# A change to a kernel

A Trainium2 kernel in raw Bass. Each change is traced through the code before it is run; then its result is given, and at the end why.

## The inputs

From the reference program:

~~~python
D_MODEL = 1024
BATCH = 1
SEQ = 512
DEPTH = 2
N_META = 16
S5_WIDTH = 512
S5_GROUP = 16
S5_GROUPS = S5_WIDTH // S5_GROUP
S5_STATE = 64
DT_MIN = 1e-3
DT_MAX = 1e-1
LRU_WIDTH = 512
LRU_HEADS = 8
LRU_HEAD_DIM = LRU_WIDTH // LRU_HEADS
CONV_WIDTH = 4
LRU_C = 8.0
N_BRANCH = 2
D_IN = S5_WIDTH + 2 * LRU_WIDTH + N_BRANCH * D_MODEL
DENSE_FF = 3 * D_MODEL
N_EXPERTS = 8
TOP_K = 2
EXPERT_FF = 3 * D_MODEL // 2
MOE_BLOCK = 256
N_DENSE = (DEPTH + 1) // 2
N_MOE = DEPTH // 2
EPS = 1e-6
kernel_name = "hybrid_s5_rglru_gated_moe_trunk"
~~~

The reference program's inputs, by name, type and shape:

~~~text
x: float32 [1, 512, 1024]
meta_tokens: float32 [16, 1024]
mix_norm: float32 [2, 1024]
w_in: float32 [2, 1024, 3584]
merge_bias: float32 [2, 2048]
s5_lambda_re: float32 [2, 32, 64]
s5_lambda_im: float32 [2, 32, 64]
s5_log_dt: float32 [2, 32]
s5_b_re: float32 [2, 32, 64, 16]
s5_b_im: float32 [2, 32, 64, 16]
s5_c_re: float32 [2, 32, 16, 64]
s5_c_im: float32 [2, 32, 16, 64]
s5_d: float32 [2, 512]
s5_w_glu: float32 [2, 512, 512]
s5_b_glu: float32 [2, 512]
s5_w_proj: float32 [2, 512, 1024]
lru_conv_w: float32 [2, 4, 512]
lru_conv_b: float32 [2, 512]
lru_w_rgate: float32 [2, 8, 64, 64]
lru_b_rgate: float32 [2, 512]
lru_w_igate: float32 [2, 8, 64, 64]
lru_b_igate: float32 [2, 512]
lru_lambda: float32 [2, 512]
lru_w_proj: float32 [2, 512, 1024]
w_out: float32 [2, 1024, 1024]
ffn_norm: float32 [2, 1024]
dense_w_gate: float32 [1, 1024, 3072]
dense_w_up: float32 [1, 1024, 3072]
dense_w_down: float32 [1, 3072, 1024]
router_w: float32 [1, 1024, 8]
router_b: float32 [1, 8]
moe_w_gate: float32 [1, 8, 1024, 1536]
moe_w_up: float32 [1, 8, 1024, 1536]
moe_w_down: float32 [1, 8, 1536, 1024]
final_norm: float32 [1024]
~~~

## The kernel

This version passes the check below. Parts that the changes do not touch are left out, as marked.

~~~python
from contextlib import ExitStack
import concourse.bass as bass
from concourse import mybir
F32 = mybir.dt.float32
F32R = mybir.dt.float32r
ALU = mybir.AluOpType
ACT = mybir.ActivationFunctionType
AX_X = mybir.AxisListType.X
P = 128
D = 1024
DK = D // P
META = 16
T = 512 + META
TH = T // 2
LAYERS = 2
W5 = 512
MT = W5 // P
GROUPS, GC, GS = 32, 16, 64
L = P // GC
NC = T // L
GB = 4
NB = GROUPS // GB
PADW = (2 * L - 1) * GC
SP2 = LAYERS * GROUPS
FF = 1536
FT = FF // P
# ... lines 27 to 32 stand in the diff
RING = 3
U_IN = 28
U_GLU = 2
U_MIX = U_IN + U_GLU + 8 + 8
U_FF = 3 * FT
STEP = 6
UNITS = LAYERS * U_MIX + (2 + EXPERTS) * U_FF
# ... lines 40 to 50 stand in the diff
        def region(nbytes):
            start = cursor[0]
            cursor[0] += (nbytes + 31) // 32 * 32
            return start
        def place(name, shape, dt=F32, at=None):
            n = 4
            for s in shape[1:]:
                n *= s
            if at is None:
                start = region(n)
            else:
                start = at[0]
                at[0] += (n + 31) // 32 * 32
                assert at[0] <= at[1], name
            return nc.alloc_sbuf_tensor_at(name, shape, dt, offset=start)
# ... lines 66 to 68 left out
        def sem(name):
            return ctx.enter_context(nc.semaphore(name))
        H = shared(4 * 2 * DK * T)
        h = H()
# ... lines 73 to 78 stand in the diff
        wh = [place(f"wh{i}", [P, UNIT], F32R) for i in range(RING)]
        wl = [place(f"wl{i}", [P, UNIT], F32R) for i in range(RING)]
        FFR = shared(4 * 2 * FT * T)
        f = FFR()
# ... lines 83 to 110 left out
        by = place("by", [P, GB, GC], at=f)
# ... lines 112 to 116 left out
        LR = shared(4 * (14 * T + T + 3 + 8))
# ... lines 118 to 122 left out
        th = place("th", [P, 2, T], at=f)
        xpad = place("xpad", [P, T + 3], at=f)
        uperm = place("uperm", [P, MT, L, NC], at=[LR()[0] + 4 * 8 * T, LR()[1]])
# ... lines 126 to 137 stand in the diff
        ys = place("ys", [P, 2, GB, NC])
        rs = place("rs", [P, T], at=[LR()[0] + 4 * 8 * T, LR()[1]])
        cols = place("cols", [P, NCOL])
# ... lines 141 to 151 left out
        ones = place("ones", [P, P])
        ident = place("ident", [P, P])
# ... lines 154 to 156 left out
        lg = place("lg", [P, TB, EXPERTS])
        cmp1 = place("cmp1", [P, TB, EXPERTS, EXPERTS], at=[UU()[0], UU()[1]])
        cmp2 = place("cmp2", [P, TB, EXPERTS, EXPERTS], at=[UU()[0] + 4 * TB * 64, UU()[1]])
        rank = place("rank", [P, TB, EXPERTS])
# ... lines 161 to 167 stand in the diff
        raw_landed = [sem(f"raw_landed{i}") for i in range(RING)]
        hi_ready = [sem(f"hi_ready{i}") for i in range(RING)]
        lo_ready = [sem(f"lo_ready{i}") for i in range(RING)]
        unit_done = [sem(f"unit_done{i}") for i in range(RING)]
        acc_free = [sem(f"acc_free{i}") for i in range(2)]
        x_landed, small_landed = sem("x_landed"), sem("small_landed")
        const_ready = sem("const_ready")
        hs_ready, sq_ready, ss_ready, rms_ready = sem("hs_ready"), sem("sq_ready"), sem("ss_ready"), sem("rms_ready")
        hn_ready, xh_ready, xl_ready = sem("hn_ready"), sem("xh_ready"), sem("xl_ready")
# ... lines 177 to 183 left out
        gates_ready = sem("gates_ready")
        pb_landed = [sem("pb_landed0"), sem("pb_landed1")]
        wg_landed = sem("wg_landed")
        m1t_ready, tab_ready, c_ready = sem("m1t_ready"), sem("tab_ready"), sem("c_ready")
        p1_done, p2_done, p3_done = sem("p1_done"), sem("p2_done"), sem("p3_done")
        m_act, m_dve, m2_ready, rot_ready = sem("m_act"), sem("m_dve"), sem("m2_ready"), sem("rot_ready")
        ys_ready, y_out, y_in = sem("ys_ready"), [sem("y_out0"), sem("y_out1")], sem("y_in")
        y1_ready, y1h_ready, y1l_ready = sem("y1_ready"), sem("y1h_ready"), sem("y1l_ready")
# ... lines 192 to 202 stand in the diff
        def use(u, more=0):
            return u % RING, u // RING + more
        def halves(x):
# ... lines 206 to 212 left out
        ff_u = [U_MIX, 2 * U_MIX + 2 * U_FF]
        ff_acc = [ACC_MIX, 2 * ACC_MIX + 2 * ACC_FF]
        ff_e0 = [0, 2]
        ff_n = [2, EXPERTS]
        hs_at_norm = [0, 8, 24, 32, 96]
        def slot_of(k):
            return divmod(k - 4, 3) if k >= 4 else (None, None)
        KIND = [("u", m) for m in range(MT)]
# ... lines 221 to 224 left out
        def _(sp):
            sp.dma_start(cols[:, :], cols_d).then_inc(small_landed, 16)
            for m in range(DK):
                sp.dma_start(hs[:, m, :], xT[:, m, :]).then_inc(x_landed, 16)
            for u in range(RING):
                sp.dma_start(raw[u][:, :], W[u, :, :]).then_inc(raw_landed[u], 16)
            with sp.Fori(1, UNITS // RING) as it:
                for s in range(RING):
                    sp.wait_ge(lo_ready[s], it)
                    sp.dma_start(raw[s][:, :], W[it * RING + s, :, :]).then_inc(raw_landed[s], 16)
            for u in range(UNITS // RING * RING, UNITS):
# ... lines 236 to 245 stand in the diff
            chain = [0]
            def link(ins):
                chain[0] += 1
                ins.then_inc(pool_chain, 1)
                pool.wait_ge(pool_chain, chain[0])
            def tt(out, a, b, op):
                link(g.tensor_tensor(out, a, b, op))
# ... lines 253 to 307 left out
            for k in range(1, 7):
                ar, ai = sqr[:, k - 1, :], sqi[:, k - 1, :]
                tt(t1, ar, ar, ALU.mult)
                tt(t2, ai, ai, ALU.mult)
                tt(t3, ar, ai, ALU.mult)
                tt(sqr[:, k, :], t1, t2, ALU.subtract)
# ... lines 314 to 319 stand in the diff
                for b in range(2):
                    pool.dma_start(pbuf[:, b, :, :], s5m[l, b, :, :, :]).then_inc(pb_landed[b], 16)
                link(g.memset(m1t[:, :, L * GC:PADW], 0.0))
# ... lines 323 to 325 left out
                for b in range(NB):
# ... lines 327 to 366 left out
                    for i in range(1, 7):
# ... lines 368 to 378 left out
                        last = g.tensor_tensor(sinT[:, :, k:k + n], z2, z4, ALU.add)
                        if i < 6:
                            link(last)
# ... lines 382 to 390 stand in the diff
            chain = [0]
            def link(ins):
                chain[0] += 1
                ins.then_inc(act_chain, 1)
                act.wait_ge(act_chain, chain[0])
            def split_hi(u, more=0):
                if isinstance(u, int) and isinstance(more, int) and u + RING * more >= UNITS:
                    return
                s, n = use(u, more)
                act.wait_ge(raw_landed[s], n * 16 + 16)
                if u >= RING:
                    act.wait_ge(unit_done[s], n)
                a.activation(wh[s][:, :], raw[s][:, :], ACT.Copy).then_inc(hi_ready[s], 1)
            def arrived(u, more=0):
                s, n = use(u, more)
                act.wait_ge(unit_done[s], n + 1)
            def norm(i):
                for m in range(DK):
                    if i == 0:
                        act.wait_ge(x_landed, 16 * DK)
                    else:
                        act.wait_ge(hs_ready, hs_at_norm[i] - DK + m + 1)
                    a.activation(hn[:, m, :], hs[:, m, :], ACT.Square).then_inc(sq_ready, 1)
# ... lines 414 to 420 stand in the diff
                    a.activation(xh[:, m, :], hn[:, m, :], ACT.Copy).then_inc(xh_ready, 1)
            def lru_pair(l, q):
                n = l * 2 + q
# ... lines 424 to 560 left out
            def down(u0, e, last):
                more = e * (U_FF // RING)
                for j in range(FT):
                    if not (last and j >= FT - 2):
                        split_hi(u0 + 2 * FT + j + 2, more)
# ... lines 566 to 580 left out
            for l in range(LAYERS):
                if l:
                    for m in range(DK):
                        act.wait_ge(hs_ready, hs_at_norm[2] - DK + m + 1)
                    act.dma_start(hs_d, hs[:, :, :]).then_inc(hs_saved, 16)
# ... lines 586 to 607 stand in the diff
            chain = [0]
            def link(ins):
                chain[0] += 1
                ins.then_inc(dve_chain, 1)
                dve.wait_ge(dve_chain, chain[0])
            def tt(out, a, b, op):
                return v.tensor_tensor(out, a, b, op)
            def split_lo(u, more=0):
                if isinstance(u, int) and isinstance(more, int) and u + RING * more >= UNITS:
                    return
                s, n = use(u, more)
                dve.wait_ge(hi_ready[s], n + 1)
                tt(wl[s][:, :], raw[s][:, :], wh[s][:, :].bitcast(F32), ALU.subtract).then_inc(lo_ready[s], 1)
            def arrived(u, more=0):
# ... lines 622 to 644 stand in the diff
                w = lambda k: col("conv_w", l, 4 * k + m)
                if n == 0:
                    dve.wait_ge(c_ready, 1)
                dve.wait_ge(acc_free[0], mix_acc[l] + 2 + m + 1)
                link(v.tensor_scalar(xc[:, m, :], xpad[:, 0:T], w(0), col("conv_b", l, m), ALU.mult, ALU.add))
                for k in range(1, 4):
                    last = v.scalar_tensor_tensor(out=xc[:, m, :], in0=xpad[:, k:k + T], scalar=w(k),
# ... lines 652 to 775 left out
            def expert(l, u0, e, e_all):
                with dve.Fori(0, 2 * FT // STEP) as it:
                    more = e * (U_FF // RING) + it * (STEP // RING)
                    for i in range(STEP // 2):
# ... lines 780 to 782 left out
                        split_lo(u + 3, more)
                        arrived(u + 1, more)
                        uses = e * ACC_FF + it * (STEP // 2) + (i + ff_acc[l] + 1)
# ... lines 786 to 795 stand in the diff
            def down(l, u0, e, e_all, last):
                more = e * (U_FF // RING)
                for j in range(FT):
# ... lines 799 to 859 left out
            for l in range(LAYERS):
                if l:
                    norm(2)
                    mixer(1)
                    norm(3)
                    k = slice(0, TOK)
# ... lines 866 to 872 stand in the diff
                    tt(cmp1[k], other, mine, ALU.is_gt)
                    link(tt(cmp2[k], other, mine, ALU.is_equal))
# ... lines 875 to 880 stand in the diff
                    link(v.reduce_max(v2[k], gtmp[k], AX_X))
                    tt(v2[k], v2[k], v1[k], ALU.subtract).then_inc(d_ready, 1)
                    dve.wait_ge(ex_ready, 1)
# ... lines 884 to 902 stand in the diff
            def free(s, n):
                if not isinstance(n, int) or n > 0:
                    pe.wait_ge(acc_free[s], n)
            def unit(u, jobs, more=0):
                s, n = use(u, more)
                pe.wait_ge(lo_ready[s], n + 1)
                for k, a, hi, lo, first, last in jobs:
                    w_hi, w_lo = (x[s][:, k * P:(k + 1) * P] for x in (wh, wl))
# ... lines 911 to 916 left out
            def norm(i):
                if i == 0:
                    pe.wait_ge(const_ready, 1)
                for m in range(DK):
                    pe.wait_ge(sq_ready, i * DK + m + 1)
                    for b in range(2):
                        ins = mm(side[:, b, 0:TH], ones[:, :], hn[:, m, b * TH:(b + 1) * TH],
                                 start=m == 0, stop=m == DK - 1)
                ins.then_inc(ss_ready, 1)
# ... lines 926 to 1016 left out
            def down(l, u0, e, e_all):
                more = e * (U_FF // RING)
                for q in range(FT // 3):
                    tiles = [(2 * q + i, k) for i in range(2) for k in range(FT)]
                    for j in range(3):
                        jobs = []
                        for p, (m, k) in enumerate(tiles[8 * j:8 * j + 8]):
                            jobs.append((p, m % 2, fh[:, k, :], fl[:, k, :], k == 0, k == FT - 1))
                        pe.wait_ge(fl_ready, e_all * FT + (8 if q == 0 and j == 0 else FT))
                        for m, k in tiles[8 * j:8 * j + 8]:
                            if k == 0:
                                free(m % 2, e * ACC_FF + (ff_acc[l] + FT + q))
                        unit(u0 + 2 * FT + 3 * q + j, jobs, more)
# ... lines 1030 to 1032 left out
            for l in range(LAYERS):
                if l:
                    norm(2)
# ... lines 1036 to 1054 stand in the diff
                    down(l, ff_u[l], e, e + ff_e0[l])
# ... lines 1056 to 1065 stand in the diff
    return DK * (1, 4)[l]
def xl_mix_end(l):
    return xh_at_mix(l) + DK
def layout(inputs):
    import numpy as np
    a = {k: np.asarray(v) for k, v in inputs.items()}
    arrays = {}
    x = np.concatenate([a["meta_tokens"], a["x"][0]], axis=0)
    tiles = lambda v: np.moveaxis(v.reshape(-1, P, *v.shape[1:]), 0, 1)
    arrays["xT"] = tiles(x.T)
    W = np.empty((UNITS, P, UNIT), np.float32)
    at = [0]
# ... lines 1078 to 1086 left out
        put(np.stack([g, u], axis=1).reshape(-1, P, P))
# ... lines 1088 to 1104 left out
                ffn(a["moe_w_gate"][0, e], a["moe_w_up"][0, e], a["moe_w_down"][0, e])
    assert at[0] == UNITS
    arrays["W"] = W
# ... lines 1108 to 1115 stand in the diff
    cols[:, c:c + LAYERS * n] = np.tile(a["s5_d"].reshape(SP2, GC).T, (L, 1))
    arrays["cols"] = cols
    lam = [np.tile(a[k].reshape(SP2, GS).T, (2, 1)) for k in ("s5_lambda_re", "s5_lambda_im")]
# ... lines 1119 to 1123 left out
    m = np.stack(both, axis=2).reshape(LAYERS, P, 4, NB, GB * GC)
    arrays["s5m"] = m.transpose(0, 3, 1, 2, 4)
    wr, wi = (a[k].reshape(LAYERS, MT, P, LRU_WB).transpose(0, 2, 1, 3) for k in ("lru_w_rgate", "lru_w_igate"))
# ... lines 1127 to 1132 stand in the diff
    from concourse import bacc
    from concourse.bass_utils import run_bass_kernel_spmd
# ... lines 1135 to 1144 stand in the diff
~~~

## The check

Each version is built for the chip and then run in the instruction-level simulator with its race detector on. The run must end, and the outputs must be finite and agree with the reference within bounds. A version can fail by a data race, a semaphore race, a deadlock, NaN or inf, wrong values, a read of memory that it has not written, or a refusal by the build. The simulator fills memory that was never written with NaN and refuses most reads of bytes that still belong to an earlier tile.

## Change 1, to the kernel above

~~~diff
--- before.py
+++ after.py
@@ -27,6 +27,13 @@
 EXPERTS = 8
 TOK = 88
 TB = T // TOK
+S = 216
+SH = S // 2
+QMAX = -(-T // S) - 1
+EXTRA = 2 * T // S
+SLOTS = (EXPERTS + EXTRA) * S
+ZROWS = 8
+U32 = mybir.dt.uint32
 EPS = 1e-6
 LRU_C = 8.0
 UNIT = 8 * P
@@ -40,11 +47,11 @@
 ACC_MIX, ACC_FF = 28, 16
 COLS, _at = {}, 0
 for _name, _n in (("mix_norm", 8), ("ffn_norm", 8), ("merge_bias", 16), ("conv_w", 16), ("conv_b", 4),
-                  ("b_r", 4), ("b_i", 4), ("lam", 4), ("b_glu", 4), ("s5_d", 32), ("final_norm", 4)):
+                  ("b_r", 4), ("b_i", 4), ("lam", 4), ("b_glu", 4), ("s5_d", 32)):
     COLS[_name] = (_at, _n)
     _at += LAYERS * _n
 NCOL = _at
-def build(nc, xT, W, cols_d, s5p, s5m, wg, rw, rb, out, hs_d, u_d, y_d, g_d):
+def build(nc, xT, W, cols_d, s5p, s5m, wg, rw, rb, fg, out, hs_d, u_d, y_d, xg_d, yg_d):
     ctx = ExitStack()
     with ctx:
         cursor = [16512]
@@ -73,6 +80,7 @@
         hs = place("hs", [P, DK, T], at=h)
         hn = place("hn", [P, DK, T], at=h)
         gates = place("gates", [P, 2 * DK, T], at=H())
+        xh_at = cursor[0]
         xh = place("xh", [P, DK, T], F32R)
         xl = place("xl", [P, DK, T], F32R)
         raw = [place(f"raw{i}", [P, UNIT]) for i in range(RING)]
@@ -126,12 +134,12 @@
         f = LR()
         gt = place("gt", [P, 2, T], at=f)
         ft = place("ft", [P, 2, T], at=f)
-        gbc = place("gbc", [P, EXPERTS, T], at=f)
+        f = [LR()[0] + 4 * 12 * T, LR()[1]]
+        zero = place("zero", [P, D], at=f)
         f = LR()
         pp = {n: place("p_" + n, [P, SP2], at=f) for n in
               ("lr", "li", "ldt", "dt", "ang", "k", "red", "red2", "sin", "cos", "mag", "num", "den",
                "rden", "t1", "t2", "t3")}
-        tri = place("tri", [P, EXPERTS, EXPERTS], at=f)
         UU = shared(4 * GROUPS * NC)
         uu = place("uu", [P, GROUPS, NC], at=UU())
         yt = place("yt", [P, MT, L, NC], at=UU())
@@ -161,7 +169,52 @@
         gate = place("gate", [P, TB, EXPERTS])
         gtmp = place("gtmp", [P, TB, EXPERTS])
         v1, v2, ex, g1, g2 = (place(n, [P, TB]) for n in ("v1", "v2", "ex", "g1", "g2"))
-        gT = place("gT", [EXPERTS, T], at=LR())
+        idx = place("idx", [P, 2, TB], U32)
+        tab = place("tab", [P, EXTRA + 1], U32)
+        ssq = place("ssq", [P, TB])
+        f = [xh_at, xh_at + 4 * 2 * DK * T]
+        hn_tok = place("hn_tok", [TOK, TB, D], at=f)
+        f = [xh_at, xh_at + 4 * 2 * DK * T]
+        xgh = place("xgh", [P, DK, S], F32R, at=f)
+        xgl = place("xgl", [P, DK, S], F32R, at=f)
+        f = FFR()
+        fgh = place("fgh", [P, FT, S], F32R, at=f)
+        fgl = place("fgl", [P, FT, S], F32R, at=f)
+        hs_tok = place("hs_tok", [TOK, TB, D], at=f)
+        gmb = place("gmb", [TOK, D], at=f)
+        f = LR()
+        tri = place("tri", [P, EXPERTS, EXPERTS], at=f)
+        tris = place("tris", [P, TOK], at=f)
+        sel1 = place("sel1", [P, TB, EXPERTS], at=f)
+        sel2 = place("sel2", [P, TB, EXPERTS], at=f)
+        mask = place("mask", [P, TB, EXPERTS], at=f)
+        off = place("off", [P, TB + 1, EXPERTS], at=f)
+        pos = place("pos", [P, TB, EXPERTS], at=f)
+        qq = place("qq", [P, TB, EXPERTS], at=f)
+        big = place("big", [P, TB, EXPERTS], at=f)
+        slot = place("slot", [P, TB, EXPERTS], at=f)
+        ev, oneE, extra, incl, ebase, xtmp = (place(n, [P, EXPERTS], at=f) for n in
+                                              ("ev", "oneE", "extra", "incl", "ebase", "xtmp"))
+        iv = place("iv", [P, EXTRA], at=f)
+        oneI = place("oneI", [P, EXTRA], at=f)
+        in1 = place("in1", [P, EXTRA, EXPERTS], at=f)
+        in2 = place("in2", [P, EXTRA, EXPERTS], at=f)
+        tabf = place("tabf", [P, EXTRA + 1], at=f)
+        sf = place("sf", [P, 2, TB], at=f)
+        f = [LR()[0] + 4 * 3 * T, LR()[1]]
+        gx = place("gx", [P, S], at=f)
+        fx = place("fx", [P, S], at=f)
+        xt = place("xt", [SH, 2, D], at=f)
+        f = H()
+        f[0] += 4 * DK * T
+        y_t = place("y_t", [P, DK, S], at=f)
+        ytok = place("ytok", [SH, 2, D], at=f)
+        f = H()
+        ya = place("ya", [TOK, 2, D], at=f)
+        yb = place("yb", [TOK, 2, D], at=f)
+        f = [xh_at, xh_at + 4 * 2 * DK * T]
+        ot = place("ot", [TOK, 2, D], at=f)
+        sqt = place("sqt", [TOK, D], at=f)
         assert cursor[0] <= nc.sbuf_usable_end
         acc = ctx.enter_context(nc.psum_tensor("acc", [P, 2, 2, 512], F32))
         side = ctx.enter_context(nc.psum_tensor("side", [P, 4, 512], F32))
@@ -192,11 +245,19 @@
         sg_ready, y2_ready, y2h_ready, y2l_ready = sem("sg_ready"), sem("y2_ready"), sem("y2h_ready"), sem("y2l_ready")
         mg_ready = sem("mg_ready")
         g_ready, f_ready, fh_ready, fl_ready = sem("g_ready"), sem("f_ready"), sem("fh_ready"), sem("fl_ready")
-        lg_done, gate_ready, gT_done, gT_ready, g_out, g_in, ex_ready, d_ready = (
-            sem(n) for n in ("lg_done", "gate_ready", "gT_done", "gT_ready", "g_out", "g_in", "ex_ready", "d_ready"))
+        lg_done, ex_ready, d_ready, mask_ready, pos_done, slot_ready, tab_ready2 = (
+            sem(n) for n in ("lg_done", "ex_ready", "d_ready", "mask_ready", "pos_done", "slot_ready", "table_ready"))
+        zero_set, zeroed, tok_done, hn_tok_ready, hs_tok_ready, scattered, gm_landed = (
+            sem(n) for n in ("zero_set", "zeroed", "tok_done", "hn_tok_ready", "hs_tok_ready", "scattered", "gm_landed"))
+        xt_landed, xt_read, xgh_ready, xgl_ready = (sem(n) for n in ("xt_landed", "xt_read", "xgh_ready", "xgl_ready"))
+        fx_ready, fgh_ready, fgl_ready = sem("fx_ready"), sem("fgh_ready"), sem("fgl_ready")
+        y_tr, ytok_ready, y_stored, tail_free = sem("y_tr"), sem("ytok_ready"), sem("y_stored"), sem("tail_free")
+        ya_in, sum_ready, rms2_ready, sq2_ready, ot_ready = (
+            [sem("ya_in0"), sem("ya_in1")], sem("sum_ready"), sem("rms2_ready"), sem("sq2_ready"), sem("ot_ready"))
         out_done = sem("out_done")
         act_chain, dve_chain, pool_chain = sem("act_chain"), sem("dve_chain"), sem("pool_chain")
         block = ctx.enter_context(nc.Block())
+        ZDMAS = -(-SLOTS // P)
         def col(name, layer, tile):
             at, n = COLS[name]
             return cols[:, at + layer * n + tile:at + layer * n + tile + 1]
@@ -236,10 +297,21 @@
                 s, n = use(u)
                 sp.wait_ge(lo_ready[s], n)
                 sp.dma_start(raw[s][:, :], W[u, :, :]).then_inc(raw_landed[s], 16)
-            for m in range(DK):
-                sp.wait_ge(hn_ready, 4 * DK + m + 1)
-                sp.dma_start(out[:, m, :], hn[:, m, :]).then_inc(out_done, 16)
-            sp.wait_ge(out_done, 16 * DK)
+            sp.wait_ge(tab_ready2, 1)
+            n_extra = sp.value_load(tab[0:1, 0:1], min_val=0, max_val=EXTRA)
+            with sp.If(n_extra > 0):
+                with sp.Fori(0, n_extra) as i:
+                    e = sp.value_load(tab[0:1, bass.ds(i + 1, 1)], min_val=0, max_val=EXPERTS - 1)
+                    with sp.Fori(0, U_FF // RING) as it:
+                        for j in range(RING):
+                            s, n = use(UNITS + j, i * (U_FF // RING) + it)
+                            sp.wait_ge(lo_ready[s], n)
+                            sp.dma_start(raw[s][:, :], W[e * U_FF + it * RING + (ff_u[1] + j), :, :])\
+                              .then_inc(raw_landed[s], 16)
+            for t in range(TB):
+                sp.wait_ge(ot_ready, t + 1)
+                sp.dma_start(out[t * TOK:(t + 1) * TOK, :], ot[:, t % 2, :]).then_inc(out_done, 16)
+            sp.wait_ge(out_done, 16 * TB)
         @block.gpsimd
         def _(pool):
             g = nc.gpsimd
@@ -314,6 +386,12 @@
                 tt(sqi[:, k, :], t3, t3, ALU.add)
             for l in range(LAYERS):
                 if l:
+                    pool.wait_ge(hs_ready, hs_at_norm[1])
+                    link(g.memset(zero[:, :], 0.0))
+                    for z in range(0, SLOTS, P):
+                        n = min(P, SLOTS - z)
+                        pool.dma_start(xg_d[z:z + n, :], zero[0:n, :]).then_inc(zeroed, 16)
+                    pool.wait_ge(zeroed, ZDMAS * 16)
                     pool.wait_ge(hs_ready, hs_at_norm[2])
                 for r in range(2):
                     pool.dma_start(gw[:, r, :, :], wg[l, :, r, :, :]).then_inc(wg_landed, 16)
@@ -382,9 +460,41 @@
                     last.then_inc(tab_ready, 1)
                     pool.wait_ge(tab_ready, done + 1)
             pool.wait_ge(xl_ready, 5 * DK)
+            pool.dma_start(gmb[:, :], fg).then_inc(gm_landed, 16)
+            link(g.memset(tris[:, :], 1.0))
+            link(g.affine_select(out=tris[:, :], in_=tris[:, :], compare_op=ALU.is_gt, fill=0.0, base=0,
+                                 pattern=[[1, TOK]], channel_multiplier=-1))
             link(g.memset(tri[:, :, :], 1.0))
             g.affine_select(out=tri[:, :, :], in_=tri[:, :, :], compare_op=ALU.is_gt, fill=0.0, base=0,
                             pattern=[[1, EXPERTS], [-1, EXPERTS]], channel_multiplier=0).then_inc(const_ready, 1)
+            pool.wait_ge(zeroed, ZDMAS * 16)
+            pool.wait_ge(slot_ready, 1)
+            for t in range(TB):
+                pool.wait_ge(hn_tok_ready, t + 1)
+                for k in range(2):
+                    pool.indirect_dma_start(xg_d, bass.IndirectOffsetOnAxis(ap=idx[0:TOK, k, t:t + 1], axis=0),
+                                            hn_tok[:, t, :], None).then_inc(scattered, 16)
+            pool.wait_ge(scattered, 2 * TB * 16)
+            def rows(d, b):
+                return d[bass.ds(b * S, S), :].rearrange("(h p) c -> p h c", h=2)
+            pool.dma_start(xt[:, :, :], xg_d[0:S, :].rearrange("(h p) c -> p h c", h=2)).then_inc(xt_landed, 16)
+            with pool.Fori(1, EXPERTS) as b:
+                pool.wait_ge(xt_read, b)
+                pool.dma_start(xt[:, :, :], rows(xg_d, b)).then_inc(xt_landed, 16)
+            pool.wait_ge(tab_ready2, 1)
+            n_extra = pool.value_load(tab[0:1, 0:1], min_val=0, max_val=EXTRA)
+            with pool.If(n_extra > 0):
+                with pool.Fori(0, n_extra) as i:
+                    pool.wait_ge(xt_read, i + EXPERTS)
+                    pool.dma_start(xt[:, :, :], rows(xg_d, i + EXPERTS)).then_inc(xt_landed, 16)
+            pool.wait_ge(y_stored, (n_extra + (EXPERTS + 1)) * 16)
+            for t in range(TB):
+                if t >= 2:
+                    pool.wait_ge(sum_ready, t - 1)
+                for k, dst in ((0, ya), (1, yb)):
+                    pool.indirect_dma_start(dst[:, t % 2, :], None, yg_d,
+                                            bass.IndirectOffsetOnAxis(ap=idx[0:TOK, k, t:t + 1], axis=0))\
+                        .then_inc(ya_in[t % 2], 16)
         @block.scalar
         def _(act):
             a = nc.scalar
@@ -414,7 +524,7 @@
                 act.wait_ge(ss_ready, i + 1)
                 link(a.activation(halves(rs[:, :]), side[:, 0:2, 0:TH], ACT.Copy, scale=1.0 / D))
                 a.activation(rs[:, :], rs[:, :], ACT.Sqrt, bias=EPS).then_inc(rms_ready, 1)
-                if i == 4:
+                if i == 3:
                     return
                 for m in range(DK):
                     act.wait_ge(hn_ready, i * DK + m + 1)
@@ -586,22 +696,76 @@
                     norm(2)
                     mixer(1)
                     norm(3)
-                    act.wait_ge(d_ready, 1)
-                    a.activation(ex[0:TOK, :], v2[0:TOK, :], ACT.Exp).then_inc(ex_ready, 1)
-                    act.wait_ge(gT_done, 1)
-                    for i in range(2):
-                        link(a.activation(gT[:, i * TH:(i + 1) * TH], side[0:EXPERTS, 1 + i, 0:TH], ACT.Copy))
-                    act.dma_start(g_d, gT[:, :]).then_inc(g_out, 16)
-                    act.wait_ge(g_out, 16)
-                    act.wait_ge(mg_ready, 2 * DK)
-                    act.dma_start(gbc[:, :, :], g_d.partition_broadcast(P)).then_inc(g_in, 16)
+                    continue
                 with act.Fori(0, ff_n[l] - 1) as e:
                     expert(l, ff_u[l], e, e + ff_e0[l])
                     down(ff_u[l], e, False)
                 e = ff_n[l] - 1
                 expert(l, ff_u[l], e, e + ff_e0[l])
-                down(ff_u[l], e, l == LAYERS - 1)
-            norm(4)
+                down(ff_u[l], e, False)
+            act.wait_ge(mg_ready, 2 * DK)
+            act.wait_ge(d_ready, 1)
+            a.activation(ex[0:TOK, :], v2[0:TOK, :], ACT.Exp).then_inc(ex_ready, 1)
+            for t in range(TB):
+                act.wait_ge(tok_done, t + 1)
+                a.activation(hn_tok[:, t, :].rearrange("p (b c) -> p b c", b=2), side[0:TOK, 0:2, :],
+                             ACT.Copy).then_inc(hn_tok_ready, 1)
+            a.nop().then_inc(y_stored, 16)
+            def gather_hi(b):
+                act.wait_ge(xt_read, b + 1)
+                for c in range(4):
+                    a.activation(xgh[:, 2 * c:2 * c + 2, :], side[:, c, 0:2 * S].rearrange("p (m s) -> p m s", m=2),
+                                 ACT.Copy).then_inc(xgh_ready, 1)
+            def moe_block(b, nxt, ahead):
+                more, u0 = b * (U_FF // RING), ff_u[1]
+                def hi(i, extra=0):
+                    if ahead or i < U_FF:
+                        split_hi(u0 + i, more + extra)
+                with act.Fori(0, 2 * FT // STEP) as it:
+                    inner = it * (STEP // RING)
+                    for i in range(STEP // 2):
+                        m = it * (STEP // 2) + i
+                        split_hi(u0 + 2 * i + 2, more + inner)
+                        arrived(u0 + 2 * i, more + inner)
+                        a.activation(gx[:, :], acc[:, 0, 0, 0:S], ACT.Silu).then_inc(acc_free[0], 1)
+                        split_hi(u0 + 2 * i + 3, more + inner)
+                        act.wait_ge(fx_ready, b * FT + m + 1)
+                        a.activation(fgh[:, m, :], fx[:, :], ACT.Copy).then_inc(fgh_ready, 1)
+                for j in range(FT):
+                    hi(2 * FT + j + 2)
+                    if j == 1 and nxt:
+                        gather_hi(b + 1)
+                    if j in (7, FT - 1):
+                        rows_back(b, j // FT if j == 7 else 1)
+            def rows_back(b, c):
+                act.wait_ge(y_tr, 2 * b + c + 1)
+                if c == 0:
+                    act.wait_ge(y_stored, b * 16 + 16)
+                a.activation(ytok[:, :, c * 512:(c + 1) * 512], side[0:SH, 2 * c:2 * c + 2, :],
+                             ACT.Copy).then_inc(ytok_ready, 1)
+                if c == 1:
+                    act.wait_ge(ytok_ready, 2 * b + 2)
+                    act.dma_start(yg_d[bass.ds(b * S, S), :].rearrange("(h p) c -> p h c", h=2),
+                                  ytok[:, :, :]).then_inc(y_stored, 16)
+            gather_hi(0)
+            with act.Fori(0, EXPERTS - 1) as b:
+                moe_block(b, True, True)
+            moe_block(EXPERTS - 1, False, False)
+            act.wait_ge(tab_ready2, 1)
+            n_extra = act.value_load(tab[0:1, 0:1], min_val=0, max_val=EXTRA)
+            with act.If(n_extra > 0):
+                with act.Fori(0, n_extra) as i:
+                    b = i + EXPERTS
+                    for j in range(2):
+                        split_hi(ff_u[1] + j, b * (U_FF // RING))
+                    gather_hi(b)
+                    moe_block(b, False, False)
+            for t in range(TB):
+                act.wait_ge(sum_ready, t + 1)
+                a.activation(sqt[:, :], hs_tok[:, t, :], ACT.Square, accum_out=ssq[0:TOK, t:t + 1]).then_inc(sq2_ready, 1)
+                act.wait_ge(sq2_ready, t + 1)
+                a.activation(ssq[0:TOK, t:t + 1], ssq[0:TOK, t:t + 1], ACT.Sqrt, scale=1.0 / D, bias=EPS)\
+                    .then_inc(rms2_ready, 1)
         @block.vector
         def _(dve):
             v = nc.vector
@@ -622,23 +786,19 @@
                 s, n = use(u, more)
                 dve.wait_ge(unit_done[s], n + 1)
             def norm(i):
-                name, layer = (("mix_norm", 0), ("ffn_norm", 0), ("mix_norm", 1), ("ffn_norm", 1), ("final_norm", 0))[i]
+                name, layer = (("mix_norm", 0), ("ffn_norm", 0), ("mix_norm", 1), ("ffn_norm", 1))[i]
                 dve.wait_ge(rms_ready, i + 1)
                 link(v.reciprocal(rs[:, :], rs[:, :]))
                 def lower(m):
                     dve.wait_ge(xh_ready, xh_at_norm(i) + m + 1)
                     tt(xl[:, m, :], hn[:, m, :], xh[:, m, :].bitcast(F32), ALU.subtract).then_inc(xl_ready, 1)
                 for m in range(DK):
-                    if i < 4:
-                        g = col(name, layer, m)
-                    else:
-                        at = COLS["final_norm"][0]
-                        g = cols[:, at + m:at + m + 1]
+                    g = col(name, layer, m)
                     v.scalar_tensor_tensor(out=hn[:, m, :], in0=hs[:, m, :], scalar=g, in1=rs[:, :],
                                            op0=ALU.mult, op1=ALU.mult).then_inc(hn_ready, 1)
-                    if m and i < 4:
+                    if m and i < 3:
                         lower(m - 1)
-                if i < 4:
+                if i < 3:
                     lower(DK - 1)
             def conv(l, m):
                 n = l * MT + m
@@ -786,10 +946,7 @@
                         dve.wait_ge(acc_free[0], uses)
                         tt(halves(ft[:, 0, :]), halves(gt[:, 0, :]), acc[:, 1, :, 0:TH], ALU.mult).then_inc(acc_free[1], 1)
                         dve.wait_ge(acc_free[1], uses)
-                        if l:
-                            tt(ft[:, 0, :], ft[:, 0, :], gbc[:, e, :], ALU.mult).then_inc(f_ready, 1)
-                        else:
-                            v.nop().then_inc(f_ready, 1)
+                        v.nop().then_inc(f_ready, 1)
                         dve.wait_ge(fh_ready, e_all * FT + m + 1)
                         tt(fl[:, m, :], ft[:, 0, :], fh[:, m, :].bitcast(F32), ALU.subtract).then_inc(fl_ready, 1)
                         dve.wait_ge(fl_ready, e_all * FT + m + 1)
@@ -866,7 +1023,7 @@
                     dve.wait_ge(lg_done, 1)
                     dve.wait_ge(const_ready, 4)
                     w3, w4 = [TOK, TB, EXPERTS], [TOK, TB, EXPERTS, EXPERTS]
-                    link(tt(lg[k, :, :], side[k, 0, 0:TB * EXPERTS].rearrange("p (t e) -> p t e", t=TB),
+                    link(tt(lg[k, :, :], acc[k, 0, 0, 0:TB * EXPERTS].rearrange("p (t e) -> p t e", t=TB),
                             rbs[k, :].unsqueeze(1).to_broadcast(w3), ALU.add))
                     mine = lg[k, :, :].unsqueeze(3).to_broadcast(w4)
                     other = lg[k, :, :].unsqueeze(2).to_broadcast(w4)
@@ -875,6 +1032,9 @@
                     link(tt(cmp2[k], cmp2[k], tri[k].unsqueeze(1).to_broadcast(w4), ALU.mult))
                     link(tt(cmp1[k], cmp1[k], cmp2[k], ALU.add))
                     link(v.reduce_sum(rank[k], cmp1[k], AX_X))
+                    v.tensor_scalar(sel1[k], rank[k], 0.0, 0.0, ALU.is_equal, ALU.add)
+                    link(v.tensor_scalar(sel2[k], rank[k], 1.0, 0.0, ALU.is_equal, ALU.add))
+                    tt(mask[k], sel1[k], sel2[k], ALU.add).then_inc(mask_ready, 1)
                     v.reduce_max(v1[k], lg[k], AX_X)
                     link(v.tensor_scalar(gtmp[k], rank[k], 0.0, -1e30, ALU.is_equal, ALU.mult))
                     link(tt(gtmp[k], gtmp[k], lg[k], ALU.add))
@@ -884,19 +1044,123 @@
                     link(v.tensor_scalar(g1[k], ex[k], 1.0, 0.0, ALU.add, ALU.add))
                     link(v.reciprocal(g1[k], g1[k]))
                     link(tt(g2[k], g1[k], ex[k], ALU.mult))
-                    v.tensor_scalar(gate[k], rank[k], 0.0, 0.0, ALU.is_equal, ALU.add)
-                    link(v.tensor_scalar(gtmp[k], rank[k], 1.0, 0.0, ALU.is_equal, ALU.add))
-                    tt(gate[k], gate[k], g1[k].unsqueeze(2).to_broadcast(w3), ALU.mult)
-                    link(tt(gtmp[k], gtmp[k], g2[k].unsqueeze(2).to_broadcast(w3), ALU.mult))
-                    tt(gate[k], gate[k], gtmp[k], ALU.add).then_inc(gate_ready, 1)
-                    dve.wait_ge(g_in, 16)
+                    continue
                 with dve.Fori(0, ff_n[l] - 1) as e:
                     expert(l, ff_u[l], e, e + ff_e0[l])
                     down(l, ff_u[l], e, e + ff_e0[l], False)
                 e = ff_n[l] - 1
                 expert(l, ff_u[l], e, e + ff_e0[l])
-                down(l, ff_u[l], e, e + ff_e0[l], l == LAYERS - 1)
-            norm(4)
+                down(l, ff_u[l], e, e + ff_e0[l], False)
+            for t in range(TB):
+                dve.wait_ge(tok_done, t + 1)
+                v.tensor_copy(hs_tok[:, t, :].rearrange("p (b c) -> p b c", b=2), side[0:TOK, 2:4, :])\
+                    .then_inc(hs_tok_ready, 1)
+            w8, wi = [TOK, TB, EXPERTS], [TOK, EXTRA, EXPERTS]
+            v.memset(oneE[k], 1.0)
+            v.memset(oneI[k], 1.0)
+            link(v.memset(off[k, 0, :], 0.0))
+            v.tensor_tensor_scan(ev[k], oneE[k], oneE[k], -1.0, ALU.mult, ALU.add)
+            link(v.tensor_tensor_scan(iv[k], oneI[k], oneI[k], -1.0, ALU.mult, ALU.add))
+            dve.wait_ge(pos_done, 1)
+            counts = acc[k, 1, 1, 0:TB * EXPERTS].rearrange("p (t e) -> p t e", t=TB)
+            for t in range(TB):
+                link(tt(off[k, t + 1, :], off[k, t, :], counts[:, t, :], ALU.add))
+            before = acc[k, 1, 0, 0:TB * EXPERTS].rearrange("p (t e) -> p t e", t=TB)
+            link(tt(pos[k], before, off[k, 0:TB, :], ALU.add))
+            def steps(out, tmp, x):
+                link(v.tensor_scalar(out, x, float(S), 0.0, ALU.is_ge, ALU.add))
+                for q in range(2, QMAX + 1):
+                    link(v.tensor_scalar(tmp, x, float(q * S), 0.0, ALU.is_ge, ALU.add))
+                    link(tt(out, out, tmp, ALU.add))
+            link(v.tensor_scalar(xtmp[k], off[k, TB, :], 1.0, 0.0, ALU.subtract, ALU.add))
+            steps(extra[k], ebase[k], xtmp[k])
+            link(v.tensor_tensor_scan(incl[k], oneE[k], extra[k], 0.0, ALU.mult, ALU.add))
+            link(tt(ebase[k], incl[k], extra[k], ALU.subtract))
+            steps(qq[k], slot[k], pos[k])
+            link(v.tensor_scalar(big[k], pos[k], float(S), 0.0, ALU.is_ge, ALU.add))
+            link(tt(xtmp[k], ebase[k], ev[k], ALU.subtract))
+            link(v.tensor_scalar(xtmp[k], xtmp[k], float(EXPERTS - 1), 0.0, ALU.add, ALU.add))
+            link(tt(slot[k], qq[k], xtmp[k].unsqueeze(1).to_broadcast(w8), ALU.add))
+            link(tt(slot[k], slot[k], big[k], ALU.mult))
+            link(tt(slot[k], slot[k], ev[k].unsqueeze(1).to_broadcast(w8), ALU.add))
+            link(tt(slot[k], slot[k], qq[k], ALU.subtract))
+            link(v.scalar_tensor_tensor(out=slot[k].rearrange("p t e -> p (t e)"),
+                                        in0=slot[k].rearrange("p t e -> p (t e)"), scalar=float(S),
+                                        in1=pos[k].rearrange("p t e -> p (t e)"), op0=ALU.mult, op1=ALU.add))
+            tt(qq[k], slot[k], sel1[k], ALU.mult)
+            link(tt(big[k], slot[k], sel2[k], ALU.mult))
+            v.reduce_sum(sf[k, 0, :], qq[k], AX_X)
+            link(v.reduce_sum(sf[k, 1, :], big[k], AX_X))
+            v.tensor_copy(idx[k], sf[k]).then_inc(slot_ready, 1)
+            ib = iv[k].unsqueeze(2).to_broadcast(wi)
+            tt(in1[k], ib, ebase[k].unsqueeze(1).to_broadcast(wi), ALU.is_ge)
+            link(tt(in2[k], ib, incl[k].unsqueeze(1).to_broadcast(wi), ALU.is_lt))
+            link(tt(in1[k], in1[k], in2[k], ALU.mult))
+            link(tt(in1[k], in1[k], ev[k].unsqueeze(1).to_broadcast(wi), ALU.mult))
+            v.tensor_copy(tabf[k, 0:1], incl[k, EXPERTS - 1:EXPERTS])
+            link(v.reduce_sum(tabf[k, 1:EXTRA + 1], in1[k], AX_X))
+            v.tensor_copy(tab[k], tabf[k]).then_inc(tab_ready2, 1)
+            def gather_lo(b):
+                for c in range(4):
+                    dve.wait_ge(xgh_ready, b * 4 + c + 1)
+                    tt(xgl[:, 2 * c:2 * c + 2, :], side[:, c, 0:2 * S].rearrange("p (m s) -> p m s", m=2),
+                       xgh[:, 2 * c:2 * c + 2, :].bitcast(F32), ALU.subtract).then_inc(xgl_ready, 1)
+            def moe_block(b, nxt, ahead):
+                more, u0 = b * (U_FF // RING), ff_u[1]
+                with dve.Fori(0, 2 * FT // STEP) as it:
+                    inner = it * (STEP // RING)
+                    for i in range(STEP // 2):
+                        m = it * (STEP // 2) + i
+                        split_lo(u0 + 2 * i + 2, more + inner)
+                        split_lo(u0 + 2 * i + 3, more + inner)
+                        arrived(u0 + 2 * i + 1, more + inner)
+                        uses = b * ACC_FF + it * (STEP // 2) + (i + ff_acc[1] + 1)
+                        dve.wait_ge(acc_free[0], uses)
+                        tt(fx[:, :], gx[:, :], acc[:, 1, 0, 0:S], ALU.mult).then_inc(acc_free[1], 1)
+                        dve.wait_ge(acc_free[1], uses)
+                        v.nop().then_inc(fx_ready, 1)
+                        dve.wait_ge(fgh_ready, b * FT + m + 1)
+                        tt(fgl[:, m, :], fx[:, :], fgh[:, m, :].bitcast(F32), ALU.subtract).then_inc(fgl_ready, 1)
+                        dve.wait_ge(fgl_ready, b * FT + m + 1)
+                for j in range(FT):
+                    if ahead or j < FT - 2:
+                        split_lo(u0 + 2 * FT + j + 2, more)
+                    if j % 3:
+                        m = 2 * (j // 3) + (j % 3 - 1)
+                        arrived(u0 + 2 * FT + j, more)
+                        v.tensor_copy(y_t[:, m, :], acc[:, m % 2, 0, 0:S]).then_inc(acc_free[m % 2], 1)
+                    if j == 1 and nxt:
+                        gather_lo(b + 1)
+            gather_lo(0)
+            with dve.Fori(0, EXPERTS - 1) as b:
+                moe_block(b, True, True)
+            moe_block(EXPERTS - 1, False, False)
+            dve.wait_ge(tab_ready2, 1)
+            n_extra = dve.value_load(tab[0:1, 0:1], min_val=0, max_val=EXTRA)
+            with dve.If(n_extra > 0):
+                with dve.Fori(0, n_extra) as i:
+                    b = i + EXPERTS
+                    for j in range(2):
+                        split_lo(ff_u[1] + j, b * (U_FF // RING))
+                    gather_lo(b)
+                    moe_block(b, False, False)
+            dve.wait_ge(gm_landed, 16)
+            def normed(t):
+                dve.wait_ge(rms2_ready, t + 1)
+                link(v.reciprocal(ssq[k, t:t + 1], ssq[k, t:t + 1]))
+                if t >= 2:
+                    dve.wait_ge(out_done, 16 * (t - 1))
+                v.scalar_tensor_tensor(out=ot[:, t % 2, :], in0=hs_tok[:, t, :], scalar=ssq[k, t:t + 1],
+                                       in1=gmb[:, :], op0=ALU.mult, op1=ALU.mult).then_inc(ot_ready, 1)
+            for t in range(TB):
+                dve.wait_ge(ya_in[t % 2], 32 * (t // 2 + 1))
+                link(v.scalar_tensor_tensor(out=hs_tok[:, t, :], in0=ya[:, t % 2, :], scalar=g1[k, t:t + 1],
+                                            in1=hs_tok[:, t, :], op0=ALU.mult, op1=ALU.add))
+                v.scalar_tensor_tensor(out=hs_tok[:, t, :], in0=yb[:, t % 2, :], scalar=g2[k, t:t + 1],
+                                       in1=hs_tok[:, t, :], op0=ALU.mult, op1=ALU.add).then_inc(sum_ready, 1)
+                if t:
+                    normed(t - 1)
+            normed(TB - 1)
         @block.tensor
         def _(pe):
             mm = nc.tensor.matmul
@@ -1036,19 +1300,28 @@
                     mixer(1)
                     norm(3)
                     pe.wait_ge(hn_ready, 4 * DK)
-                    pe.wait_ge(rms_ready, 4)
                     pe.wait_ge(prep_pool, 16 * 5)
                     for t in range(TB):
                         for k in range(DK):
-                            ins = mm(side[0:TOK, 0, t * EXPERTS:(t + 1) * EXPERTS], hn[:, k, t * TOK:(t + 1) * TOK],
+                            ins = mm(acc[0:TOK, 0, 0, t * EXPERTS:(t + 1) * EXPERTS], hn[:, k, t * TOK:(t + 1) * TOK],
                                      rws[:, k, :], start=k == 0, stop=k == DK - 1)
                     ins.then_inc(lg_done, 1)
-                    pe.wait_ge(gate_ready, 1)
                     for t in range(TB):
-                        at = t % 3 * TOK
-                        ins = mm(side[0:EXPERTS, 1 + t // 3, at:at + TOK], gate[0:TOK, t, :], ident[0:TOK, 0:TOK],
-                                 start=True, stop=True)
-                    ins.then_inc(gT_done, 1)
+                        if t:
+                            pe.wait_ge(hn_tok_ready, t)
+                            pe.wait_ge(hs_tok_ready, t)
+                        if t == 1:
+                            pe.wait_ge(mask_ready, 1)
+                            sel = mask[0:TOK, :, :].rearrange("p t e -> p (t e)")
+                            mm(acc[0:TOK, 1, 0, 0:TB * EXPERTS], tris[0:TOK, :], sel, start=True, stop=True)
+                            mm(acc[0:TOK, 1, 1, 0:TB * EXPERTS], ones[0:TOK, 0:TOK], sel, start=True, stop=True)\
+                                .then_inc(pos_done, 1)
+                        for src, bank in ((hn, 0), (hs, 2)):
+                            for m in range(DK):
+                                ins = nc.tensor.transpose(side[0:TOK, bank + m // 4, m % 4 * P:(m % 4 + 1) * P],
+                                                          src[:, m, t * TOK:(t + 1) * TOK], ident[:, :])
+                        ins.then_inc(tok_done, 1)
+                    continue
                 pe.wait_ge(xl_ready, xl_at_norm(2 * l + 1) + DK)
                 with pe.Fori(0, ff_n[l] - 1) as e:
                     expert(l, ff_u[l], e, e + ff_e0[l])
@@ -1056,10 +1329,74 @@
                 e = ff_n[l] - 1
                 expert(l, ff_u[l], e, e + ff_e0[l])
                 down(l, ff_u[l], e, e + ff_e0[l])
-            norm(4)
+            def slot_unit(u, jobs, more):
+                s, n = use(u, more)
+                pe.wait_ge(lo_ready[s], n + 1)
+                for k, a, hi, lo, first, last in jobs:
+                    w_hi, w_lo = (x[s][:, k * P:(k + 1) * P] for x in (wh, wl))
+                    mm(acc[:, a, 0, 0:S], w_hi, hi, start=first, stop=False)
+                    mm(acc[:, a, 0, 0:S], w_hi, lo, start=False, stop=False)
+                    ins = mm(acc[:, a, 0, 0:S], w_lo, hi, start=False, stop=last)
+                ins.then_inc(unit_done[s], 1)
+            def turn_rows(b):
+                pe.wait_ge(xt_landed, b * 16 + 16)
+                for m in range(DK):
+                    for h in range(2):
+                        at = m % 2 * S + h * SH
+                        ins = nc.tensor.transpose(side[:, m // 2, at:at + SH], xt[:, h, m * P:(m + 1) * P],
+                                                  ident[0:SH, 0:SH])
+                ins.then_inc(xt_read, 1)
+            def moe_block(b, nxt):
+                more, u0 = b * (U_FF // RING), ff_u[1]
+                pe.wait_ge(xgl_ready, b * 4 + 4)
+                with pe.Fori(0, 2 * FT // STEP) as it:
+                    inner = it * (STEP // RING)
+                    for i in range(STEP):
+                        if i % 2 == 0:
+                            free(0, b * ACC_FF + it * (STEP // 2) + (i // 2 + ff_acc[1]))
+                        else:
+                            pe.wait_ge(acc_free[1], b * ACC_FF + it * (STEP // 2) + (i // 2 + ff_acc[1]))
+                        slot_unit(u0 + i, [(k, i % 2, xgh[:, k, :], xgl[:, k, :], k == 0, k == DK - 1)
+                                           for k in range(DK)], more + inner)
+                for q in range(FT // 3):
+                    tiles = [(2 * q + i, k) for i in range(2) for k in range(FT)]
+                    for j in range(3):
+                        pe.wait_ge(fgl_ready, b * FT + (8 if q == 0 and j == 0 else FT))
+                        here = tiles[8 * j:8 * j + 8]
+                        for m, k in here:
+                            if k == 0:
+                                free(m % 2, b * ACC_FF + (ff_acc[1] + FT + q))
+                        slot_unit(u0 + 2 * FT + 3 * q + j,
+                                  [(p, m % 2, fgh[:, k, :], fgl[:, k, :], k == 0, k == FT - 1)
+                                   for p, (m, k) in enumerate(here)], more)
+                        if q == 0 and j == 1 and nxt:
+                            turn_rows(b + 1)
+                        if 3 * q + j in (7, FT - 1):
+                            c = 0 if 3 * q + j == 7 else 1
+                            pe.wait_ge(xgl_ready, b * 4 + (8 if nxt else 4))
+                            for i in range(2):
+                                pe.wait_ge(acc_free[i], b * ACC_FF + (ff_acc[1] + FT + 2 * c + 2))
+                            for h in range(2):
+                                for m in range(4):
+                                    ins = nc.tensor.transpose(side[0:SH, 2 * c + h, m * P:(m + 1) * P],
+                                                              y_t[:, 4 * c + m, h * SH:(h + 1) * SH], ident[:, :])
+                            ins.then_inc(y_tr, 1)
+            turn_rows_first = lambda: (pe.wait_ge(hn_tok_ready, TB), pe.wait_ge(hs_tok_ready, TB), turn_rows(0))
+            turn_rows_first()
+            with pe.Fori(0, EXPERTS - 1) as b:
+                moe_block(b, True)
+            moe_block(EXPERTS - 1, False)
+            pe.wait_ge(tab_ready2, 1)
+            n_extra = pe.value_load(tab[0:1, 0:1], min_val=0, max_val=EXTRA)
+            with pe.If(n_extra > 0):
+                with pe.Fori(0, n_extra) as i:
+                    b = i + EXPERTS
+                    pe.wait_ge(ytok_ready, b * 2)
+                    turn_rows(b)
+                    moe_block(b, False)
 LRU_WB = 64
 def xh_at_norm(i):
-    return DK * (0, 2, 3, 5)[i]
+    return DK * (0, 2, 3)[i]
 def xl_at_norm(i):
     return xh_at_norm(i)
 def xh_at_mix(l):
@@ -1108,8 +1445,7 @@
     cols = np.empty((P, NCOL), np.float32)
     for name, key in (("mix_norm", "mix_norm"), ("ffn_norm", "ffn_norm"), ("merge_bias", "merge_bias"),
                       ("conv_w", "lru_conv_w"), ("conv_b", "lru_conv_b"), ("b_r", "lru_b_rgate"),
-                      ("b_i", "lru_b_igate"), ("lam", "lru_lambda"), ("b_glu", "s5_b_glu"),
-                      ("final_norm", "final_norm")):
+                      ("b_i", "lru_b_igate"), ("lam", "lru_lambda"), ("b_glu", "s5_b_glu")):
         c, n = COLS[name]
         cols[:, c:c + LAYERS * n] = a[key].reshape(-1, P).T
     c, n = COLS["s5_d"]
@@ -1127,6 +1463,7 @@
     arrays["wg"] = np.stack([wr, wi], axis=2)
     arrays["rw"] = tiles(a["router_w"][0])
     arrays["rb"] = np.broadcast_to(a["router_b"], (P, EXPERTS))
+    arrays["fg"] = np.broadcast_to(a["final_norm"], (TOK, D))
     return {"in_" + k: np.ascontiguousarray(v) for k, v in arrays.items()}
 def kernel(**inputs):
     import numpy as np
@@ -1135,10 +1472,10 @@
     arrays = layout(inputs)
     nc = bacc.Bacc("TRN2", target_bir_lowering=False, num_devices=1)
     args = [nc.dram_tensor(k, v.shape, F32, kind="ExternalInput").ap() for k, v in arrays.items()]
-    out = nc.dram_tensor("out_0", (P, DK, T), F32, kind="ExternalOutput").ap()
+    out = nc.dram_tensor("out_0", (T, D), F32, kind="ExternalOutput").ap()
     scratch = [nc.dram_tensor(n, s, F32).ap() for n, s in
                (("hs_d", (P, DK, T)), ("u_d", (GROUPS, GC, L, NC)), ("y_d", (GROUPS, GC, L, NC)),
-                ("g_d", (EXPERTS, T)))]
+                ("xg_d", (SLOTS, D)), ("yg_d", (SLOTS, D)))]
     build(nc, *args, out, *scratch)
     r = run_bass_kernel_spmd(nc, [arrays], core_ids=[0]).results[0]["out_0"]
-    return np.ascontiguousarray(np.moveaxis(r, 1, 0).reshape(D, T).T[None, META:])
+    return np.ascontiguousarray(r[None, META:])
~~~

### Trace

1. Hunks in order.
 - Constants: S=216, SH=108, QMAX=2, EXTRA=4, SLOTS=12*216=2592. T=528, TOK=88, TB=6.
 - `final_norm` leaves `cols`; `fg`, `xg_d`, `yg_d` arrive; `g_d` goes.
 - Placements: `zero`, token-major tiles in the xh, FFR, LR and H regions, and standalone `idx`, `tab`, `ssq`.
 - Semaphores: a new set for routing, slot blocks and the tail; the gT set goes.
 - SP: extra-block weight loads, then row output through `ot` and `out_done`.
 - Pool: zero fill, `tris`, scatter, row loads, final gather.
 - ACT: norm(3) ends early; `hn_tok`, `moe_block`, `rows_back`, row norm.
 - DVE: slot arithmetic, `moe_block`, weighted sum, `normed`.
 - PE: logits move to `acc`; transposes through `side`; slot blocks.
 - Host: `out` is (T, D).

2. Regions, in bytes. In LR the small routing tiles end near 2784 and `gx` starts at 4*3*528=6336. `gx` and `fx` take 864 each and `xt` 8192, ending at 16256, below `rs` at 16896. `zero` spans 25344..29440 inside 31724. In FFR, `fgh` and `fgl` take 10368 each, `hs_tok` 24576 and `gmb` 4096: 49408 of 50688. In H, `y_t`+`ytok` = 15104 in the second 16896, and `ya`+`yb` = 16384 in the first. In the xh region `hn_tok` takes 24576 of 33792. Standalone growth is about a hundred bytes. Regions fit.

3. Does dropping `pe.wait_ge(rms_ready, 4)` expose `side`? ACT reads side[0:2], then Sqrt raises `rms_ready`, DVE waits for it and writes hn, and PE waits `hn_ready, 4 * DK`. That chain covers the read. The mixer's last readers of side banks 2 and 3 are in left-out lines; no claim rests on them.

4. Token transposes. At t=0 PE fills four banks and raises `tok_done`; ACT takes banks 0,1 and DVE banks 2,3. At t=1 PE waits `hn_tok_ready, 1`, `hs_tok_ready, 1` and `mask_ready`. DVE raises `mask_ready` before waiting `ex_ready`, and ACT gives Exp before its first `tok_done` wait, so no cycle forms.

5. Slot numbers. `ev` scans from -1 to 0..7. `tris[p,j]` is 1 for j>p, an exclusive prefix count; `ones` gives tile totals. For q=0 the slot is e*S+pos. For q>=1 the formula gives (ebase+7)*S+pos, which equals block 8+ebase+q-1 at row pos-q*S. The counts sum to 1056, so there are at most 4 extra blocks, and a count of 528 gives 2 = QMAX. Values are small integers, exact in fp32. Each op has at most one PSUM input.

6. Who writes `xg_d` rows without a token? 21 zero DMAs, ZDMAS=ceil(2592/128)=21, waited in full (336) before scatter. Each token's two slots are distinct rows. All 12 scatters share `scattered`, but the wait is the total, 192. `yg_d` is gathered only at slots of blocks that ran. Nothing unwritten is read.

7. Weight ring. UNITS=452: the first extra unit has slot 2, n=150. `split_hi(ff_u[1], 96)` with u=164 gives slot 2, 54+96=150. Block 7 stops at unit 164+252+35=451. In block 0 the gate/up loop splits up to local unit 25 and the down loop continues from 26; with `ahead` it reaches 37, the next block's first two. The counts agree.

8. `acc_free`: ff_acc[1]=88, and each block adds 12 plus 4 per bank, so ACC_FF=16 holds for b=0, 7 and 8. y copies: after unit 5, m 0..3 are done; PE at unit 7 waits 88+12+2. At unit 11 it waits +4, met by DVE's j=10 and 11.

9. Can `turn_rows(b + 1)` overwrite `side` while ACT still reads the rows of block b-1? ACT's last rows_back precedes its Silu work of block b, whose `acc_free[0]` PE has waited. In an extra block `ytok_ready, b * 2` does it. Before y transposes PE waits `xgl_ready` at b*4+8, or +4 without a next block. `xgh` is overwritten only after `xt_read` b+2, raised after all gate/up matmuls. The question closes.

10. `xt_landed`: block b's load waits `xt_read` b, so one DMA is in flight. `y_stored` starts with `a.nop().then_inc(y_stored, 16)`; block b waits 16*b+16 and pool waits (n_extra+9)*16, which is the nop plus 8+n_extra stores. Only one store is in flight. The Trainium skill's page "DMA: Bandwidth & Descriptors" wants a DMA semaphore at 0 at its first DMA; this one is at 16. The sums still fit, so this is a risk without a shown failure.

11. Final gather. `ya_in[t % 2]` receives two DMAs of 16 for each t, and DVE waits 32, 32, 64, 64, 96, 96. The gather for t+2 waits `sum_ready`, after the previous pair on that semaphore was awaited. The parity split closes this.

12. Final output, same shape of buffer: `ot[:, t % 2, :]`. SP runs `sp.wait_ge(ot_ready, t + 1)` and then a DMA with `.then_inc(out_done, 16)`, one semaphore for all six. DVE's `normed(t)` runs `dve.wait_ge(out_done, 16 * (t - 1))` for t>=2.
 - normed(0): writes ot slot 0, ot_ready=1; SP issues DMA 0.
 - normed(1): no out_done wait; slot 1, ot_ready=2; SP issues DMA 1 without waiting for DMA 0.
 - normed(2): waits out_done>=16, then overwrites slot 0, which DMA 0 reads.
 Is DMA 0 known to be done at 16? DMA 0 and DMA 1 can be in flight together and both add to `out_done`. The DMA page states that completion is not FIFO per issuing engine and that two in-flight DMAs sharing a semaphore can fill each other's count. Part of each may make 16 while DMA 0 still reads slot 0.

13. Does another wait close it? Between normed(1) and normed(2) DVE waits `ya_in` for t=3 and `rms2_ready, 3`, neither linked to an output DMA. SP waits only `ot_ready` until the final total. Middle trip: normed(3) waits 32 with DMA 1 and DMA 2 possibly open. Last: normed(5) waits 64 with DMAs 3 and 4 possibly open. Only the final wait of 96 is sound. The suspicion stands, and it appears on any routing.

14. Remaining tail. ACT squares `hs_tok` after `sum_ready` t+1, then Sqrt after `sq2_ready`, and DVE reciprocates after `rms2_ready`. `gmb` is waited through `gm_landed`. `g1` and `g2` were linked. These values are right.

15. Weighing. Routing, ring counts and PSUM hand-over trace clean. The `y_stored` preset is a smaller risk of the same family. The certain defect is the intermediate wait on `out_done` that increments from two concurrent DMAs can satisfy. The resulting overwrite of `ot` is its consequence, so the forecast is that the race detector reports a semaphore race, with a pass possible only if it treats one queue's DMAs as ordered.

Verdict before the run: it fails with a semaphore race (chance of passing: 22 in 100).

### Result

The version failed with a semaphore race.

~~~text
SemaphoreRace: DVE (I-6416) waits for semaphore $205 out_done >= 16, which can be met by SP (I-329) (incremented it to 16) and also by SP (I-331) (incremented it to 32): on hardware the wait may pass after either.
~~~

## Trying a fix

Step 12 found it. I-6416 is DVE's `out_done >= 16` wait in `normed(2)`; SP's I-331 reaches 32 without being ordered behind that wait or behind I-329. Each `ot` slot needs its own count, so step 13's later waits are mended too.

~~~diff
--- before.py
+++ after.py
@@ -255,5 +255,5 @@
         ya_in, sum_ready, rms2_ready, sq2_ready, ot_ready = (
             [sem("ya_in0"), sem("ya_in1")], sem("sum_ready"), sem("rms2_ready"), sem("sq2_ready"), sem("ot_ready"))
-        out_done = sem("out_done")
+        out_done = [sem("out_done0"), sem("out_done1")]
         act_chain, dve_chain, pool_chain = sem("act_chain"), sem("dve_chain"), sem("pool_chain")
         block = ctx.enter_context(nc.Block())
@@ -311,6 +311,7 @@
             for t in range(TB):
                 sp.wait_ge(ot_ready, t + 1)
-                sp.dma_start(out[t * TOK:(t + 1) * TOK, :], ot[:, t % 2, :]).then_inc(out_done, 16)
-            sp.wait_ge(out_done, 16 * TB)
+                sp.dma_start(out[t * TOK:(t + 1) * TOK, :], ot[:, t % 2, :]).then_inc(out_done[t % 2], 16)
+            for i in range(2):
+                sp.wait_ge(out_done[i], 16 * (TB // 2))
         @block.gpsimd
         def _(pool):
@@ -1150,5 +1151,5 @@
                 link(v.reciprocal(ssq[k, t:t + 1], ssq[k, t:t + 1]))
                 if t >= 2:
-                    dve.wait_ge(out_done, 16 * (t - 1))
+                    dve.wait_ge(out_done[t % 2], 16 * (t // 2))
                 v.scalar_tensor_tensor(out=ot[:, t % 2, :], in0=hs_tok[:, t, :], scalar=ssq[k, t:t + 1],
                                        in1=gmb[:, :], op0=ALU.mult, op1=ALU.mult).then_inc(ot_ready, 1)
~~~

`normed(t)` waits for 16, 16, 32, 32 at t = 2 to 5 on its slot's semaphore. The next DMA on that semaphore needs `ot_ready` from this same `normed(t)`, so its increment is ordered after the wait. SP's totals are 48 each. One more semaphore is needed, which should fit. The main risk is another fault hidden so far, such as the preset `y_stored` or wrong values in the routing. Chance of passing: 79 in 100.

The patched version passed the check.

The run confirms that two semaphores, one for each `ot` slot, remove the reported race; the patched version was not run on a chip. The patch cures the fault. It drops no part of the change: stores to the two slots may still overlap, and DVE waits only for the store that last read the slot it refills. The new waits for 16 and 32 and the two totals of 48 were run together, so none is proven alone. The printed code shows no other place that needs the same repair.

## Why change 1 failed

The deciding rule is in the Trainium skill's page "DMA: Bandwidth & Descriptors": two DMAs in flight on one semaphore can fill each other's count, and completion is not FIFO per issuing engine. Between DMAs on one semaphore, an increment that a wait did not count is safe only if it is ordered after that wait, or after the increments that the wait counted.

Before the change each output DMA read its own `hn[:, m, :]`, which nothing rewrote, and the only wait was for the total, `16 * DK`.

A chip could be harmed too. The page reports the shared-semaphore effect on trn2, and here it could put another tile's rows into `out`.

The trace in hindsight. The forecast was right. Step 12 decided it by running `normed(0)` to `normed(2)` and asking whose increments make 16. Step 13 checked that no other wait links DVE to DMA 0, and extended the doubt to the later waits. The message confirms the first wait; the later ones were not run as separate faults. Step 10's doubt, the `a.nop().then_inc(y_stored, 16)` preset before the first store, still stands in the patched version. The simulator accepts it there, which settles nothing about the chip. Step 3 left the mixer's last readers of `side` banks 2 and 3 to omitted lines and claimed nothing from them.

To carry over. When a change adds a loop of loads or stores over several buffers, check each intermediate wait on the completion semaphore: if a later DMA that the wait does not count can already be in flight, is not ordered after the increments that the wait counted, and increments the same semaphore, the count does not prove that the older DMA is done.
